# A change to a kernel

A Trainium2 kernel in Tile. Each change is traced through the code before it is run; then its result is given, and at the end why.

## The inputs

From the reference program:

~~~python
D_MODEL = 1024
BATCH = 1
SEQ = 1024
DEPTH = 1
DEC_BATCH = 1
DEC_SEQ = 32
PAST_LEN = 512
CHUNK = 64
MIX_WIDTH = D_MODEL
GLA_WIDTH = MIX_WIDTH // 2
GLA_HEADS = 4
GLA_DV = GLA_WIDTH // GLA_HEADS
GLA_DK = GLA_DV // 2
GLA_KEY_WIDTH = GLA_HEADS * GLA_DK
GLA_RANK = 16
GLA_GATE_TEMP = 16.0
GMLP_WIDTH = MIX_WIDTH - GLA_WIDTH
GMLP_GROUPS = 4
GMLP_GROUP_DIM = GMLP_WIDTH // GMLP_GROUPS
GMLP_CHUNK = 128
D_FF = 4 * D_MODEL
N_IN = 2 * GLA_KEY_WIDTH + 2 * GLA_WIDTH + GLA_RANK + 2 * GMLP_WIDTH
DN_ALPHA = (2 * DEPTH) ** 0.25
DN_BETA = (8 * DEPTH) ** -0.25
LN_EPS = 1e-5
RMS_EPS = 1e-6
kernel_name = "hybrid_gla_gmlp_streaming_encoder_step"
_first_inputs = setup_inputs
_narrow_inputs = setup_inputs
~~~

The reference program's inputs, by name, type and shape:

~~~text
x_prompt: float32 [1, 1024, 1024]
x_sample: float32 [1, 32, 1024]
state_gla: float32 [1, 1, 4, 64, 128]
c_prompt: float32 [1, 1024]
c_sample: float32 [1, 1024]
ln_in_g: float32 [1024]
ln_in_b: float32 [1024]
w_ada: float32 [1, 1024, 6144]
b_ada: float32 [1, 6144]
w_in: float32 [1, 1024, 2576]
w_gate2: float32 [1, 16, 256]
b_gate2: float32 [1, 256]
gla_norm_g: float32 [1, 128]
gmlp_ln_g: float32 [1, 512]
gmlp_ln_b: float32 [1, 512]
w_spatial: float32 [1, 4, 128, 128]
b_spatial: float32 [1, 4, 128]
w_o: float32 [1, 1024, 1024]
b_o: float32 [1, 1024]
ln1_g: float32 [1, 1024]
ln1_b: float32 [1, 1024]
w_up: float32 [1, 1024, 4096]
b_up: float32 [1, 4096]
w_down: float32 [1, 4096, 1024]
b_down: float32 [1, 1024]
ln2_g: float32 [1, 1024]
ln2_b: float32 [1, 1024]
~~~

## The kernel

This version passes the check below. Parts that the changes do not touch are left out, as marked.

~~~python
import math
from contextlib import ExitStack
import numpy as np
import concourse.bacc as _bacc
import concourse.bass as bass
import concourse.tile as tile
from concourse import mybir
from concourse.bass_utils import run_bass_kernel_spmd as _run
F32 = mybir.dt.float32
F32R = mybir.dt.float32r
U32 = mybir.dt.uint32
AF = mybir.ActivationFunctionType
# ... lines 13 to 16 left out
P = 128
D = 1024
T = 1056
KT = 8
ALPHA = 2.0 ** 0.25
LN_EPS = 1e-5
RMS_EPS = 1e-6
GCLAMP = -640.0
RSH = 2.0 ** -16
BLK = [(0, 384), (384, 384), (768, 288)]
WIN = [[(0, 128, 0), (128, 128, 0), (256, 128, 0)],
       [(0, 128, 0), (128, 128, 0), (256, 128, 0)],
       [(0, 128, 0), (128, 128, 0), (256, 32, 1)]]
SEG = [[(0, 384, 0)], [(0, 384, 0)], [(0, 256, 0), (256, 32, 1)]]
# ... lines 31 to 37 left out
U_Q, U_K, U_R, U_ZU, U_V, U_ZV, U_O, U_UP, U_DN, U_ADA = 0, 2, 4, 8, 12, 16, 20, 28, 60, 92
NU = 92 + 48
class Order:
    def __init__(self):
        self.now = 0.0
        self.streams = []
    def add(self, gen, prio):
        s = [prio, self.now, gen, None]
        self.streams.append(s)
        self.streams.sort(key=lambda x: x[0])
        return s
    def run(self, until):
        while until in self.streams:
            best = None
            for s in self.streams:
                if s[3] is not None and not s[3]():
                    continue
                if s[1] <= self.now:
                    best = s
                    break
                if best is None or s[1] < best[1]:
                    best = s
            assert best is not None, "no stream can go on"
            self.now = max(self.now, best[1])
            best[3] = None
            try:
                r = next(best[2])
            except StopIteration:
                self.streams.remove(best)
# ... lines 67 to 72 stand in the diff
def cost(n):
    return max(n / 2.4, 106.0) + 2.0
def build(tc, io):
    nc = tc.nc
    V, S, G, PE, DM = nc.vector, nc.scalar, nc.gpsimd, nc.tensor, nc.sync
    order = Order()
    ctx = ExitStack()
    with ctx:
        ctx.enter_context(tc.manual_schedule())
        cst = ctx.enter_context(tc.tile_pool(name="cst", bufs=1))
        actp = ctx.enter_context(tc.tile_pool(name="actp", bufs=1))
        dram = ctx.enter_context(tc.tile_pool(name="dram", bufs=1, space=DRAM))
# ... lines 85 to 90 stand in the diff
        DM.dma_start(pv, io["pv"])
        ident = cst.tile([P, P], F32, name="ident")
        DM.dma_start(ident, io["ident"])
        mhalf = cst.tile([P, 1], F32, name="mhalf")
        V.memset(mhalf, -0.5)
# ... lines 96 to 98 left out
        def colb(ap, w):
            return ap.rearrange("p (k o) -> p k o", o=1).to_broadcast([P, w, 2])
        def bc2(name, k=0, w=None):
            w = w or PV[name][1]
            return colb(col(name, k, w), w)
        def split(hl, st):
            S.copy(hl[:, 0], st)
            V.tensor_tensor(hl[:, 1], st, hl[:, 0].bitcast(F32), ALU.subtract)
        class Units:
            def __init__(self, us):
                self.us, self.raw, self.hl, self.i = us, [], [], 0
            def ahead(self, nl, ns):
                while len(self.raw) < min(nl, len(self.us)) or len(self.hl) < min(ns, len(self.us)):
                    if len(self.raw) - len(self.hl) < 2 and len(self.raw) < min(nl, len(self.us)):
                        st = wp.tile([P, 1024], F32, tag="wst", name="wst", bufs=2)
                        DM.dma_start(st, io["w"][self.us[len(self.raw)]])
                        self.raw.append(st)
                    else:
                        hl = wp.tile([P, 2, 1024], F32R, tag="whl", name="whl", bufs=3)
                        split(hl, self.raw[len(self.hl)])
                        self.hl.append(hl)
            def get(self, u, n=1):
                assert self.us[self.i] == u, (self.us[self.i], u)
                r0 = self.i
                self.i += n
                self.ahead(r0 + 5, r0 + 3)
                return self.hl[r0:self.i] if n > 1 else self.hl[r0]
# ... lines 126 to 130 left out
        def ada_half(pt, h, units):
            for k in range(KT):
                g = k % 4
                PE.matmul(pt[32 * g:32 * g + 32, 256 * h:256 * h + 256], sc[:, k],
                          units[k // 4][:, 256 * (k % 4):256 * (k % 4) + 256],
                          start=(k < 4), stop=(k >= 4), tile_position=(0, 32 * g))
        def ada_ev(pt, pool, bufs):
            ev = pool.tile([P, 512], F32, tag="ge", name="adaev", bufs=bufs)
            V.tensor_copy(ev, pt)
            return ev
        def ada_fin(ev, t0s):
            tp = mm()
            for t in range(4):
                PE.transpose(tp[:, 128 * t:128 * t + 128], ev[:, 128 * t:128 * t + 128], ident)
            tv = tp.rearrange("p (t g c) -> p t c g", t=4, g=4)
            for h, t0 in enumerate(t0s):
                dst = mod[:, t0:t0 + 2, :]
                V.tensor_reduce(dst, tv[:, 2 * h:2 * h + 2, 0:2, :], AX.X, ALU.add)
                V.tensor_tensor(dst, dst, bc2("b_ada", t0, 2), ALU.add)
        def modc(c, k=0, w=8):
            return mod[:, 8 * c + k:8 * c + k + w, :]
        def vec(name):
            return cst.tile([P, KT, 2], F32, name=name)
        def row_stats(src, n):
# ... lines 155 to 160 left out
            G.tensor_scalar(rs[:n], mv[:n, 1:2], LN_EPS, None, ALU.add)
            G.tensor_tensor(rs[:n], rs[:n], mhalf[:n], ALU.pow)
            nb = sm.tile([P, 1], F32, tag="nb", name="nb")
            V.tensor_scalar(nb[:n], mv[:n, 0:1], rs[:n], -1.0, ALU.mult, ALU.mult)
            return rs, nb
        def turn(tiles, b, k):
            pt = mm()
            for (off, n, _), t in zip(WIN[b], tiles):
                PE.transpose(pt[:, off:off + n], t[:n, 128 * k:128 * k + 128], ident[:n, :n])
# ... lines 170 to 178 stand in the diff
        def fm_mm(pt, hl, act, n, korder, done):
            ks = list(korder)
            for i, k in enumerate(ks):
                for j, (a, b_) in enumerate(PASS):
                    PE.matmul(pt[:, :n], hl[:, a, 128 * k:128 * k + 128], act[:, b_, k, :n],
                              start=(i == 0 and j == 0), stop=(i == 7 and j == 2))
                if i % 2 == 1:
                    if i == 7:
                        done(pt)
                    yield 6 * cost(n), 0
        def fm_tile(hl, act, n, done, korder=range(KT)):
            yield from fm_mm(mm(), hl, act, n, korder, done)
        def tm_part(pt, hls, act, off, n, width, ks):
            per = 1024 // width
            for k in ks:
                hl, kk = hls[k // per], k % per
                for j, (a, b_) in enumerate(PASS):
                    PE.matmul(pt[:n, :width], act[:, a, k, off:off + n],
                              hl[:, b_, width * kk:width * kk + width],
                              start=(k == 0 and j == 0), stop=(k == 7 and j == 2))
# ... lines 199 to 204 stand in the diff
                      + [U_K, U_Q, U_V, U_V + 1, U_K + 1, U_Q + 1, U_V + 2, U_V + 3]
                      + [U_O + m for m in range(8)] * 3 + [U_UP + m for m in range(4)])
        for g in range(7):
            main_units += [U_DN + 4 * g, U_UP + 4 * g + 4, U_DN + 4 * g + 1, U_UP + 4 * g + 5,
                           U_DN + 4 * g + 2, U_DN + 4 * g + 3, U_UP + 4 * g + 6, U_UP + 4 * g + 7]
        main_units += [U_DN + 28 + dp for dp in range(4)] * 3
        wu = Units(main_units)
# ... lines 212 to 236 stand in the diff
                    if not stage:
                        f = actp.tile([P, 2, 1024], F32, tag="fm0", name="st3")
                        stage.extend([f[:, 0], f[:, 1]])
# ... lines 240 to 398 stand in the diff
            wgl = pb.tile([P, KT, 16], F32, name="wgl")
            wg2 = pb.tile([32, 256], F32, name="wg2")
            wgr = pb.tile([P, KT, 32], F32R, name="wgr")
            msk = pb.tile([P, 4, 32], U32, name="msk")
            ones = pb.tile([P, P], F32, name="ones")
            cb_ = pb.tile([P, 3], F32, name="cb")
            glr = [pb.tile([32, BLK[b][1]], F32, name=f"glr{b}") for b in range(3)]
            att_t = [pb.tile([P, 2, 128], F32, name=f"att{i}") for i in range(2)]
            cmp_t = [pb.tile([P, 2, 32], F32, name=f"cmp{i}") for i in range(2)]
            DM.dma_start(wgl, io["w_glr"])
            DM.dma_start(wg2, io["w_g2"])
            DM.dma_start(msk, io["msk"])
            def consts_b():
                V.tensor_copy(wgr[:, :, 0:16], wgl)
                V.tensor_tensor(wgr[:, :, 16:32], wgl, wgr[:, :, 0:16].bitcast(F32), ALU.subtract)
                G.memset(ones, 1.0)
                G.memset(cb_[:, 0:1], 1.0)
                G.memset(cb_[:, 1:2], RMS_EPS * RSH)
                G.memset(cb_[:, 2:3], 0.5 * math.log(RSH))
                for t in att_t + cmp_t:
                    G.memset(t, 0.0)
            class Pair:
                def __init__(self, p):
                    self.p = p
                    self.q, self.k, self.v, self.b, self.dd = [], [], [], [], []
                    self.st = [pb.tile([P, 128], F32, name=f"st{p}{c}") for c in range(2)]
                    DM.dma_start(self.st[1], io["state"][128 * p:128 * p + 128])
                    self.elem = 0
                    self.out = 0
                    self.normed = 0
# ... lines 429 to 447 stand in the diff
                    pt = mm()
                    for k in range(KT):
                        for j in range(2):
                            PE.matmul(pt[:32, :n], wgr[:, k], hT[b][:, j, k, :n], start=(k == 0 and j == 0),
                                      stop=(k == 7 and j == 1))
                    V.tensor_copy(glr[b], pt[:32, :n])
                    yield 16 * cost(n), 0
            def proj_qk(pr, which):
                lst = getattr(pr, which)
                hl = wu.get((U_Q if which == "q" else U_K) + pr.p)
                for b in range(3):
                    n = BLK[b][1]
                    if pr.p and b > 0:
                        yield lambda: prs[0].elem >= 3 * b
                    def done(pt):
                        t = pb.tile([P, 384], F32, tag=which, name=which, bufs=4)
                        if which == "q":
                            S.mul(t[:, :n], pt[:, :n], 0.125)
                        else:
                            S.copy(t[:, :n], pt[:, :n])
                        lst.append(t)
                    yield from fm_tile(hl, hT[b], n, done)
            def proj_v(pr):
                hls = wu.get(U_V + 2 * pr.p, 2)
                for b in range(3):
                    for wi, (off, n, c) in enumerate(WIN[b]):
                        if pr.p:
                            yield lambda: prs[0].out > 3 * b + wi
                        pt = mm()
                        for ks in ((0, 1, 2, 3), (4, 5, 6, 7)):
                            tm_part(pt, hls, hT[b], off, n, 256, ks)
                            if ks[0]:
                                t = pb.tile([P, 256], F32, tag="v", name="v", bufs=9)
                                S.copy(t[:n], pt[:n, :256])
                                pr.v.append(t)
                            yield 12 * cost(256), 0
            def gate(pr):
                p = pr.p
                for b in range(3):
                    n = BLK[b][1]
                    yield lambda: prs[0].elem + prs[1].elem >= 3 * (3 * p + b - 1)
                    pt = mm()
                    PE.matmul(pt[:, :n], wg2[:, 128 * p:128 * p + 128], glr[b], start=True, stop=True)
                    e = tmp384("e")
                    bg = col("b_gate2", p)
                    S.activation(e[:, :n], pt[:, :n], AF.Abs, bias=bg)
                    S.activation(e[:, :n], e[:, :n], AF.Exp, scale=-1.0)
                    S.activation(e[:, :n], e[:, :n], AF.Ln, bias=cb_[:, 0:1])
                    g = tmp384("g")
                    V.tensor_scalar(g[:, :n], pt[:, :n], bg, 0.0, ALU.add, ALU.min)
                    V.tensor_tensor(g[:, :n], g[:, :n], e[:, :n], ALU.subtract)
                    bb = pb.tile([P, 384], F32, tag="b", name="b", bufs=4)
                    for off, w, _ in WIN[b]:
                        V.tensor_tensor_scan(bb[:, off:off + w], ones[:, :w], g[:, off:off + w], 0.0, ALU.mult, ALU.add)
                    dd = pb.tile([P, 2, 384], F32, tag="dd", name="dd", bufs=2)
# ... lines 503 to 505 left out
                    G.tensor_tensor(dv[0][:, :, 1:2], gv[:, :, 1:2], gv[:, :, 1:2], ALU.subtract)
                    G.tensor_scalar(dv[0][:, :, 0:1], gv[:, :, 1:2], -1.0, None, ALU.mult)
                    G.tensor_scalar(dv[0][:, :, 2:3], gv[:, :, 2:3], 1.0, None, ALU.mult)
                    G.tensor_tensor(dv[0][:, :, 3:4], gv[:, :, 2:3], gv[:, :, 3:4], ALU.add)
                    G.tensor_scalar(dd[:, 1, :n], dd[:, 0, :n], -1.0, None, ALU.mult)
                    pr.b.append(bb)
                    pr.dd.append(dd)
                    yield 4 * cost(n), 0
            R16 = 1.0 / 16.0
            LV = (64, 32, 16, 8, 4)
            def elem(pr, b, wi):
                off, w, _ = WIN[b][wi]
# ... lines 518 to 550 left out
            def gram(pr, b, wi, zx):
                off, w, c = WIN[b][wi]
# ... lines 553 to 587 left out
            def outp(pr, b, wi, zx, ak, o):
                off, w, c = WIN[b][wi]
                z, x, el = zx
                att, ks = ak
                vt = pr.v[3 * b + wi]
                st = pr.st[c]
                first = (c == 0 and b == 0 and wi == 0)
                ds = mm()
                for hd in range(2):
                    PE.matmul(ds[64 * hd:64 * hd + 64, :128], ks[:w, 64 * hd:64 * hd + 64],
                              vt[:w, 128 * hd:128 * hd + 128], start=True, stop=True, tile_position=(0, 64 * hd))
                for hd in range(2):
                    ov = o[hd][:, off:off + w]
                    r = slice(64 * hd, 64 * hd + 64)
                    if not first:
                        PE.matmul(ov, st[r], x[r, 3, :w], start=True, stop=False, tile_position=(64 * hd, 0))
                    PE.matmul(ov, vt[:w, 128 * hd:128 * hd + 128], att[:w, hd, :w], start=first, stop=True)
                if first:
                    V.tensor_copy(st, ds[:, :128])
                else:
                    V.scalar_tensor_tensor(st, st, el, ds[:, :128], ALU.mult, ALU.add)
                if c == 1 or (b == 2 and wi == 1):
                    DM.dma_start(io["st_s" if c else "st_p"][128 * pr.p:128 * pr.p + 128], st)
                pr.out += 1
            def gla_norm(pr, b, obs):
                n = BLK[b][1]
                sqs = []
                for hd in range(2):
                    sq = tmp384("sq")
                    S.activation(sq[:, :n], obs[hd][:, :n], AF.Square)
                    sqs.append(sq)
                yield 0, 1500
                for hd in range(2):
                    ob, sq = obs[hd], sqs[hd]
                    ms = mm()
                    PE.matmul(ms[:, :n], ones, sq[:, :n], start=True, stop=True)
# ... lines 624 to 630 stand in the diff
                pr.normed += 1
            def gla(pr):
                nxt = None
                for b in range(3):
                    o = [psb.tile([P, 512], F32, tag="o", name="o", bufs=2) for _ in range(2)]
                    for wi in range(3):
# ... lines 637 to 641 left out
                        w = WIN[b][wi][1]
                        ak = gram(pr, b, wi, zx)
                        j = 3 * b + wi + 1
# ... lines 645 to 649 left out
                        outp(pr, b, wi, zx, ak, o)
                        if wi == 2:
                            n = BLK[b][1]
# ... lines 653 to 661 left out
            def ada_stream():
                for i in range(8):
                    cb = (8, 10, 16, 18, 12, 14, 20, 22)[i]
                    pt = mm()
                    for h in range(2):
# ... lines 667 to 673 left out
                        if h == 1:
                            ev = ada_ev(pt, pb, 1)
# ... lines 676 to 682 left out
            def mod_vectors():
                V.tensor_scalar(G1, modc(2), 1.0, None, ALU.add)
                V.tensor_tensor(gb1, G1, bc2("b_o"), ALU.mult)
                V.scalar_tensor_tensor(a2, modc(4), 1.0, bc2("ln1_g"), ALU.add, ALU.mult)
                V.scalar_tensor_tensor(c2, modc(4), 1.0, bc2("ln1_b"), ALU.add, ALU.mult)
                V.tensor_tensor(c2, c2, modc(3), ALU.add)
                V.tensor_scalar(G2, modc(5), 1.0, None, ALU.add)
                V.tensor_tensor(c3, G2, bc2("b_down"), ALU.mult)
                V.scalar_tensor_tensor(c3, bc2("ln1_b"), ALPHA, c3, ALU.mult, ALU.add)
                V.tensor_scalar(ag1, col("ln1_g", 0, 8), ALPHA, None, ALU.mult)
            mhl, y = [None] * 3, [None] * 3
            KO = (4, 5, 6, 7, 0, 1, 2, 3)
            def mix_split(b):
                yield lambda: prs[1].normed > b
                t = actp.tile([P, 2, KT, BLK[b][1]], F32R, tag=f"act{b}", name=f"mhl{b}")
                for k in KO:
                    S.copy(t[:, 0, k], mix[b][:, k])
                    V.tensor_tensor(t[:, 1, k], mix[b][:, k], t[:, 0, k].bitcast(F32), ALU.subtract)
                    yield 0, 500
                mhl[b] = t
                y[b] = actp.tile([P, KT, BLK[b][1]], F32, tag=f"fm{b}", name=f"y{b}")
            def out_proj(b, pool):
                yield lambda: mhl[b] is not None
                s0, n = BLK[b]
                for m in range(KT):
                    hl = wu.get(U_O + m)
                    bt = pool.tile([P, 384], F32, tag="tmp", name="bt", bufs=3)
                    DM.dma_start(bt[:, :n], base[m, :, s0:s0 + n])
                    def done(pt):
                        for off, w, c in SEG[b]:
                            S.activation(y[b][:, m, off:off + w], pt[:, off:off + w], AF.Identity,
                                         scale=G1[:, m, c:c + 1], bias=gb1[:, m, c:c + 1])
# ... lines 715 to 723 stand in the diff
                yield from proj_qk(prs[0], "k")
                yield from proj_qk(prs[0], "q")
                order.add(gla(prs[0]), 2)
                yield from proj_v(prs[0])
                yield from proj_qk(prs[1], "k")
                yield from proj_qk(prs[1], "q")
                order.add(gate(prs[1]), 1)
                g1 = order.add(gla(prs[1]), 3)
                yield from proj_v(prs[1])
                yield lambda: ada_done[0] == 8
                mod_vectors()
                for b in range(3):
                    order.add(mix_split(b), 4)
                yield from out_proj(0, pb)
                yield lambda: mhl[2] is not None
            m = order.add(main_b(), 6)
            order.add(ada_stream(), 5)
            order.run(m)
        with tc.tile_pool(name="pd", bufs=1, reuse_waits="tile") as pd, \
                tc.tile_pool(name="psd", bufs=1, space=PSUM, reuse_waits="tile") as psd:
            cur["ps"], cur["mm"] = psd, 8
            h2, acc = [None] * 3, [None] * 3
            def to_rows(src, off, n):
                pts = []
                for hf in range(2):
                    pt = mm()
                    for kk in range(4):
                        PE.transpose(pt[:n, 128 * kk:128 * kk + 128], src[:, 4 * hf + kk, off:off + n], ident)
                    pts.append(pt)
                rs, nb = row_stats([pt[:n] for pt in pts], n)
                t = pd.tile([P, D], F32, tag="row", name="row", bufs=4)
                for hf in range(2):
                    S.activation(t[:n, 512 * hf:512 * hf + 512], pts[hf][:n], AF.Identity, scale=rs[:n], bias=nb[:n])
                return t
            def norm1(b):
                tl = []
                for off, n, _ in WIN[b]:
                    tl.append(to_rows(y[b], off, n))
                    yield 900, 3000
                yield 0, 2500
                h2b = actp.tile([P, 2, KT, BLK[b][1]], F32R, tag=f"act{b}", name=f"h2{b}")
                accb = actp.tile([P, KT, BLK[b][1]], F32, tag=f"fm{b}", name=f"acc{b}")
                for k in range(KT):
                    pt = turn(tl, b, k)
                    tmp = pd.tile([P, 384], F32, tag="tmp", name="t2", bufs=3)
                    split_affine(h2b, pt, k, b, a2, c2, tmp)
# ... lines 770 to 775 left out
            def up_tile(hl, m, f, b):
                s0, n = BLK[b]
                def done(pt):
                    t = pd.tile([P, 384], F32, tag="tmp", name="rl", bufs=3)
                    S.activation(t[:, :n], pt[:, :n], AF.Relu, bias=col("b_up", m))
                    V.tensor_tensor(t[:, :n], t[:, :n], t[:, :n], ALU.mult)
                    S.copy(f[:, 0, s0:s0 + n], t[:, :n])
                    V.tensor_tensor(f[:, 1, s0:s0 + n], t[:, :n], f[:, 0, s0:s0 + n].bitcast(F32), ALU.subtract)
# ... lines 784 to 787 left out
            def up(m, fs):
                hl = wu.get(U_UP + m)
# ... lines 790 to 793 left out
            def down(g, dp, fs, bs):
                hl = wu.get(U_DN + 4 * g + dp)
# ... lines 796 to 857 left out
def _units(i):
    w_in, w_o = _np(i["w_in"])[0], _np(i["w_o"])[0]
    w_up, w_dn, w_ada = _np(i["w_up"])[0], _np(i["w_down"])[0], _np(i["w_ada"])[0]
    def fm(w):
# ... lines 862 to 870 left out
    return np.ascontiguousarray(np.concatenate(parts, 0))
def _pv(i):
    cols = []
    for n, (_, w) in PV.items():
        a = _np(i[{"c_p": "c_prompt", "c_s": "c_sample"}.get(n, n)]).reshape(w, 128)
        cols.append(a.T)
    return np.ascontiguousarray(np.concatenate(cols, 1))
def _masks():
    j = np.arange(128)[:, None] % 32
    t = np.arange(32)[None, :]
    m = np.zeros((128, 4, 32), np.uint32)
# ... lines 882 to 885 left out
def kernel(**i):
    f = lambda a: np.ascontiguousarray(a)
    w_in = _np(i["w_in"])[0]
    wg2 = _np(i["w_gate2"])[0]
    ins = {
        "x": f(np.concatenate([_np(i["x_prompt"])[0], _np(i["x_sample"])[0]], 0)),
        "w": _units(i),
        "pv": _pv(i),
        "ident": np.eye(128, dtype=np.float32),
        "w_glr": f(w_in[:, 1536:1552].reshape(8, 128, 16).transpose(1, 0, 2)),
        "w_g2": f(np.concatenate([wg2, wg2], 0)),
        "gmlp_g": f(_np(i["gmlp_ln_g"])),
        "gmlp_b": f(_np(i["gmlp_ln_b"])),
        "b_sp": f(_np(i["b_spatial"]).reshape(1, 512)),
        "wsT": f(_np(i["w_spatial"])[0].transpose(2, 0, 1)),
        "trilT": f(np.triu(np.ones((128, 128), np.float32))),
        "msk": _masks(),
        "state": f(_np(i["state_gla"]).reshape(256, 128)),
# ... lines 904 to 906 left out
    outs = {"y_p": (1024, D), "y_s": (32, D), "st_p": (256, 128), "st_s": (256, 128), "v_s": (32, 512)}
    nc = _bacc.Bacc("TRN2", target_bir_lowering=False, num_devices=1)
    io, arrays = {}, {}
    for n, a in ins.items():
        arrays[f"in_{n}_dram"] = a
        io[n] = nc.dram_tensor(f"in_{n}_dram", a.shape, mybir.dt.from_np(a.dtype), kind="ExternalInput").ap()
    for k, (n, s) in enumerate(outs.items()):
        io[n] = nc.dram_tensor(f"out_{k}_dram", s, F32, kind="ExternalOutput").ap()
    with tile.TileContext(nc) as tc:
        build(tc, io)
    r = _run(nc, [arrays], core_ids=[0])
    g = [r.results[0][f"out_{k}_dram"] for k in range(len(outs))]
    return (g[0].reshape(1, 1024, D), g[1].reshape(1, 32, D), g[2].reshape(1, 1, 4, 64, 128),
            g[3].reshape(1, 1, 4, 64, 128), g[4].reshape(1, 1, 32, 512))
~~~

## The check

Each version is built for the chip and then run in the instruction-level simulator with its race detector on. The run must end, and the outputs must be finite and agree with the reference within bounds. A version can fail by a data race, a semaphore race, a deadlock, NaN or inf, wrong values, a read of memory that it has not written, or a refusal by the build. The simulator fills memory that was never written with NaN and refuses most reads of bytes that still belong to an earlier tile. Tile gives a tile its slot at its first write; tiles of one tag take their slots in the order in which the code first writes them, while other ready work may be reordered; a deadlock over slots is found when the kernel is built. The race detector takes semaphore waits and drains, with what follows from them, as order. Queue order serves between TensorE's matmuls and transposes, except in the row-tile case below; on another engine it does not order a compute instruction's write after an earlier compute instruction's read, whatever the distance. It also counts as data races, when nothing orders them, two engines on one PSUM bank and 32-partition quadrant, reads included; two matmuls from different row tiles of one tiling mode into one bank and quadrant; and two Pool instructions in which different Q7 cores both read or both write the same 16 partitions, the cores being counted from each operand's start partition. A wait on an engine's compute instruction covers its earlier compute instructions. Most reads of SBUF or PSUM bytes last written under another tensor's name are refused, padding included.

## Change 1, to the kernel above

~~~diff
--- before.py
+++ after.py
@@ -67,6 +67,8 @@
                 continue
             if callable(r):
                 best[3] = r
+            elif isinstance(r, float):
+                best[1] = max(self.now, r)
             else:
                 self.now += r[0]
                 best[1] = self.now + r[1]
@@ -85,6 +87,7 @@
         sm = ctx.enter_context(tc.tile_pool(name="sm", bufs=4))
         wp = ctx.enter_context(tc.tile_pool(name="wp", bufs=1))
         cur = {}
+        bufs_of = {"t1": 2, "tmp": 3}
         def mm():
             return cur["ps"].tile([P, 512], F32, tag="mm", name="mm", bufs=cur["mm"])
         pv = cst.tile([P, NPV], F32, name="pv")
@@ -170,9 +173,11 @@
             return pt
         def split_affine(dst, pt, k, b, av, cv, tmp):
             for off, n, c in SEG[b]:
-                a_, c_ = av[:, k, c:c + 1], cv[:, k, c:c + 1]
-                S.activation(dst[:, 0, k, off:off + n], pt[:, off:off + n], AF.Identity, scale=a_, bias=c_)
-                V.tensor_scalar(tmp[:, off:off + n], pt[:, off:off + n], a_, c_, ALU.mult, ALU.add)
+                V.tensor_scalar(tmp[:, off:off + n], pt[:, off:off + n], av[:, k, c:c + 1], cv[:, k, c:c + 1],
+                                ALU.mult, ALU.add)
+            for off, n, c in SEG[b]:
+                S.activation(dst[:, 0, k, off:off + n], pt[:, off:off + n], AF.Identity,
+                             scale=av[:, k, c:c + 1], bias=cv[:, k, c:c + 1])
             n = BLK[b][1]
             G.tensor_tensor(dst[:, 1, k, :n], tmp[:, :n], dst[:, 0, k, :n].bitcast(F32), ALU.subtract)
         PASS = ((0, 0), (0, 1), (1, 0))
@@ -199,6 +204,19 @@
         hT = [actp.tile([P, 2, KT, BLK[b][1]], F32R, tag=f"act{b}", name=f"hT{b}") for b in range(3)]
         mix = [None] * 3
         base = dram.tile([KT, P, T], F32, name="base")
+        def proj_act(u0, ms, func, pool, tag):
+            for m in ms:
+                hl = wu.get(u0 + m)
+                for b in range(3):
+                    n = BLK[b][1]
+                    def done(pt):
+                        if func == AF.Gelu:
+                            ge = pool.tile([P, 384], F32, tag=tag, name="gu", bufs=bufs_of[tag])
+                            S.activation(ge[:, :n], pt[:, :n], func)
+                            V.tensor_tensor(mix[b][:, 4 + m], mix[b][:, 4 + m], ge[:, :n], ALU.mult)
+                        else:
+                            S.activation(mix[b][:, m], pt[:, :n], func)
+                    yield from fm_tile(hl, hT[b], n, done)
         a1, c1 = vec("a1"), vec("c1")
         ag, ab = cst.tile([P, KT], F32, name="ag"), cst.tile([P, KT], F32, name="ab")
         main_units = ([U_ZU + m for m in range(4)] + [U_R + m for m in range(4)]
@@ -212,25 +230,31 @@
         with tc.tile_pool(name="pa", bufs=1, reuse_waits="tile") as pa, \
                 tc.tile_pool(name="psa", bufs=1, space=PSUM, reuse_waits="tile") as psa:
             cur["ps"], cur["mm"] = psa, 8
-            xs = {}
-            def load_x(b, wi):
+            xs, at = {}, {}
+            sent = [0.0]
+            def loaded(key, nbytes):
+                sent[0] = max(sent[0], order.now) + nbytes / 290.0
+                at[key] = sent[0] + 3000.0
+            def load_x(b, wi, t):
                 off, n, _ = WIN[b][wi]
-                t = pa.tile([P, D], F32, tag="x", name="x", bufs=5)
                 s0 = BLK[b][0] + off
                 DM.dma_start(t[:n], io["x"][s0:s0 + n])
                 xs[b, wi] = t
+                loaded(("x", b, wi), n * 4096)
+            def x_tile():
+                return pa.tile([P, D], F32, tag="x", name="x", bufs=5)
             def norm_x(b, wi):
                 n, t = WIN[b][wi][1], xs[b, wi]
                 rs, nb = row_stats([t[:n, 0:512], t[:n, 512:1024]], n)
                 S.activation(t[:n], t[:n], AF.Identity, scale=rs[:n], bias=nb[:n])
-            stage = []
             f0 = actp.tile([P, 3, 1024], F32, tag="fm0", name="st0")
             f1 = actp.tile([P, 3, 1024], F32, tag="fm1", name="st1")
             f2 = actp.tile([P, 2, 1024], F32, tag="fm2", name="st2")
-            stage += [f0[:, i] for i in range(3)] + [f1[:, i] for i in range(3)] + [f2[:, i] for i in range(2)]
+            stage = [f0[:, i] for i in range(3)] + [f1[:, i] for i in range(3)] + [f2[:, i] for i in range(2)]
             for _ in range(3):
                 t = wp.tile([P, 2, 1024], F32, tag="whl", name="wst2", bufs=3)
                 stage += [t[:, 0], t[:, 1]]
+            ua, zraw, zvw = [], [], []
             def load_ada(kp):
                 r = []
                 for i, (cb, j) in enumerate(((4 + kp, 0), (4 + kp, 1), (kp, 0), (kp, 1))):
@@ -240,159 +264,160 @@
                     t = stage.pop(0)
                     DM.dma_start(t, io["w"][U_ADA + 2 * cb + j])
                     r.append(t)
-                return r
-            zraw = []
+                ua.append(r)
+                loaded(("ada", kp), 4 * 524288)
             def load_zv(i):
                 st = wp.tile([P, 1024], F32, tag="wst", name="wst", bufs=2)
                 DM.dma_start(st, io["w"][U_ZV + i])
                 zraw.append(st)
-            zvw = []
-            def split_zv(i):
-                hl = pa.tile([P, 2, 1024], F32R, tag="zvw", name="zvw", bufs=4)
-                split(hl, zraw[i])
-                zvw.append(hl)
+                loaded(("zv", i), 524288)
+            load_x(0, 0, x_tile())
+            load_ada(0)
+            load_x(0, 1, x_tile())
+            load_x(0, 2, x_tile())
+            load_zv(0)
+            load_ada(1)
+            load_zv(1)
+            load_x(1, 0, x_tile())
+            load_ada(2)
+            load_zv(2)
+            load_x(1, 1, x_tile())
+            load_ada(3)
+            load_zv(3)
+            wsT = pa.tile([P, 4, 128], F32, name="wsT")
+            DM.dma_start(wsT, io["wsT"])
+            tril = pa.tile([P, 128], F32, name="tril")
+            DM.dma_start(tril, io["trilT"])
+            gl_g = pa.tile([P, 512], F32, name="gl_g")
+            gl_b = pa.tile([P, 512], F32, name="gl_b")
+            DM.dma_start(gl_g, io["gmlp_g"].to_broadcast([P, 512]))
+            DM.dma_start(gl_b, io["gmlp_b"].to_broadcast([P, 512]))
+            bsp = pa.tile([P, 4, 128], F32, name="bsp")
+            DM.dma_start(bsp, io["b_sp"].to_broadcast([P, 512]).rearrange("p (g i) -> p g i", g=4))
+            loaded("consts", 10 * 131072)
+            def x_late():
+                yield lambda: adak[0] >= 3
+                for a_, b_ in (((1, 2), (2, 0)), ((2, 1), (2, 2))):
+                    t = wp.tile([P, 2, 1024], F32, tag="whl", name="xw", bufs=3)
+                    load_x(*a_, t[:, 0])
+                    load_x(*b_, t[:, 1])
             V.tensor_scalar(ag, col("ln_in_g", 0, 8), ALPHA, None, ALU.mult)
             V.tensor_scalar(ab, col("ln_in_b", 0, 8), ALPHA, None, ALU.mult)
-            def ada_first(kp, units):
-                pt = mm()
-                ada_half(pt, 0, units[0:2])
-                ada_half(pt, 1, units[2:4])
-                return ada_ev(pt, pa, 3)
-            def ada_first2(kp, ev):
-                ada_fin(ev, (8 + 2 * kp, 2 * kp))
-                k = 2 * kp
-                r = slice(k, k + 2)
-                V.scalar_tensor_tensor(a1[:, r], modc(1, k, 2), 1.0, bc2("ln_in_g", k, 2), ALU.add, ALU.mult)
-                V.scalar_tensor_tensor(c1[:, r], modc(1, k, 2), 1.0, bc2("ln_in_b", k, 2), ALU.add, ALU.mult)
-                V.tensor_tensor(c1[:, r], c1[:, r], modc(0, k, 2), ALU.add)
-            def to_h(b, k):
-                n_ = BLK[b][1]
-                pt = turn([xs[b, wi] for wi in range(3)], b, k)
-                tmp = pa.tile([P, 384], F32, tag="t1", name="t1", bufs=2)
-                split_affine(hT[b], pt, k, b, a1, c1, tmp)
-                bs = pa.tile([P, 384], F32, tag="bs", name="bs", bufs=2)
-                S.activation(bs[:, :n_], pt[:, :n_], AF.Identity, scale=ag[:, k:k + 1], bias=ab[:, k:k + 1])
-                DM.dma_start(base[k, :, BLK[b][0]:BLK[b][0] + n_], bs[:, :n_])
-            load_x(0, 0)
-            ua = [load_ada(0)]
-            load_x(0, 1)
-            load_x(0, 2)
-            load_zv(0)
-            ua.append(load_ada(1))
-            load_zv(1)
-            norm_x(0, 0)
-            evs = ada_first(0, ua[0])
-            norm_x(0, 1)
-            norm_x(0, 2)
-            split_zv(0)
-            ua.append(load_ada(2))
-            load_zv(2)
-            ada_first2(0, evs)
-            to_h(0, 0)
-            to_h(0, 1)
-            zp = [mm() for _ in range(3)]
-            for kp in range(4):
-                if kp < 3:
-                    evs = ada_first(kp + 1, ua[kp + 1])
-                    split_zv(kp + 1)
-                for wi in range(3):
-                    tm_part(zp[wi], zvw, hT[0], 128 * wi, 128, 512, (2 * kp,))
-                if kp < 3:
-                    ada_first2(kp + 1, evs)
-                    if kp == 0:
-                        ua.append(load_ada(3))
-                        load_zv(3)
-                        load_x(1, 0)
-                        load_x(1, 1)
-                        wsT = pa.tile([P, 4, 128], F32, name="wsT")
-                        DM.dma_start(wsT, io["wsT"])
-                        tril = pa.tile([P, 128], F32, name="tril")
-                        DM.dma_start(tril, io["trilT"])
-                        gl_g = pa.tile([P, 512], F32, name="gl_g")
-                        gl_b = pa.tile([P, 512], F32, name="gl_b")
-                        DM.dma_start(gl_g, io["gmlp_g"].to_broadcast([P, 512]))
-                        DM.dma_start(gl_b, io["gmlp_b"].to_broadcast([P, 512]))
-                        bsp = pa.tile([P, 4, 128], F32, name="bsp")
-                        DM.dma_start(bsp, io["b_sp"].to_broadcast([P, 512]).rearrange("p (g i) -> p g i", g=4))
-                for wi in range(3):
-                    tm_part(zp[wi], zvw, hT[0], 128 * wi, 128, 512, (2 * kp + 1,))
-                if kp < 3:
-                    to_h(0, 2 * kp + 2)
-                    to_h(0, 2 * kp + 3)
-            V.tensor_tensor(wsT, wsT, tril.rearrange("p (o i) -> p o i", o=1).to_broadcast([P, 4, 128]), ALU.mult)
-            mix[:] = [actp.tile([P, KT, BLK[b][1]], F32, tag=f"fm{b}", name=f"mix{b}") for b in range(3)]
+            adak, hk, xn = [0], [0, 0, 0], {}
+            def ada_first():
+                for kp in range(4):
+                    yield at["ada", kp]
+                    pt = mm()
+                    ada_half(pt, 0, ua[kp][0:2])
+                    ada_half(pt, 1, ua[kp][2:4])
+                    ev = ada_ev(pt, pa, 3)
+                    yield 2050, 900
+                    ada_fin(ev, (8 + 2 * kp, 2 * kp))
+                    k = 2 * kp
+                    r = slice(k, k + 2)
+                    V.scalar_tensor_tensor(a1[:, r], modc(1, k, 2), 1.0, bc2("ln_in_g", k, 2), ALU.add, ALU.mult)
+                    V.scalar_tensor_tensor(c1[:, r], modc(1, k, 2), 1.0, bc2("ln_in_b", k, 2), ALU.add, ALU.mult)
+                    V.tensor_tensor(c1[:, r], c1[:, r], modc(0, k, 2), ALU.add)
+                    yield 450, 0
+                    adak[0] = kp + 1
+            def x_rows():
+                for b in range(3):
+                    for wi in range(3):
+                        yield lambda: ("x", b, wi) in at
+                        yield at["x", b, wi]
+                        norm_x(b, wi)
+                        yield 0, 500
+                        xn[b, wi] = 1
+            def zv_split():
+                for i in range(4):
+                    yield at["zv", i]
+                    hl = pa.tile([P, 2, 1024], F32R, tag="zvw", name="zvw", bufs=4)
+                    split(hl, zraw[i])
+                    zvw.append(hl)
+                yield at["consts"]
+                V.tensor_tensor(wsT, wsT, tril.rearrange("p (o i) -> p o i", o=1).to_broadcast([P, 4, 128]), ALU.mult)
+            def to_h():
+                for b in range(3):
+                    yield lambda: all((b, wi) in xn for wi in range(3))
+                    n_ = BLK[b][1]
+                    if b:
+                        yield 0, 2500
+                    for k in range(KT):
+                        yield lambda: adak[0] > k // 2
+                        pt = turn([xs[b, wi] for wi in range(3)], b, k)
+                        tmp = pa.tile([P, 384], F32, tag="t1", name="t1", bufs=2)
+                        split_affine(hT[b], pt, k, b, a1, c1, tmp)
+                        bs = pa.tile([P, 384], F32, tag="bs", name="bs", bufs=2)
+                        S.activation(bs[:, :n_], pt[:, :n_], AF.Identity, scale=ag[:, k:k + 1], bias=ab[:, k:k + 1])
+                        DM.dma_start(base[k, :, BLK[b][0]:BLK[b][0] + n_], bs[:, :n_])
+                        yield 3 * 110, 900
+                        hk[b] = k + 1
+            mixed = [0]
+            def mix_tiles():
+                if not mixed[0]:
+                    mixed[0] = 1
+                    mix[:] = [actp.tile([P, KT, BLK[b][1]], F32, tag=f"fm{b}", name=f"mix{b}") for b in range(3)]
             def zv_rows(pt, b, off, n, c):
                 ge = pa.tile([P, 512], F32, tag="ge", name="ge", bufs=3)
                 S.activation(ge[:n], pt[:n], AF.Gelu)
                 rs, nb = row_stats([ge[:n]], n)
                 V.tensor_scalar(ge[:n], ge[:n], rs[:n], nb[:n], ALU.mult, ALU.add)
                 G.tensor_tensor(ge[:n], ge[:n], gl_g[:n], ALU.mult)
-                G.tensor_tensor(ge[:n], ge[:n], gl_b[:n], ALU.add)
+                V.tensor_tensor(ge[:n], ge[:n], gl_b[:n], ALU.add)
                 if c:
                     DM.dma_start(io["v_s"], ge[:n])
                 return ge
             def zv_mix(ge, b, off, n):
+                mix_tiles()
                 sp = mm()
                 for g in range(4):
                     PE.matmul(sp[:, 128 * g:128 * g + n], ge[:n, 128 * g:128 * g + 128], wsT[:n, g, :n],
                               start=True, stop=True)
                 V.tensor_tensor(mix[b][:, 4:8, off:off + n],
                                 sp.rearrange("p (g i) -> p g i", g=4)[:, :, :n], bsp[:, :, :n], ALU.add)
-            xdone = {}
-            spat, started = [0], [0]
+            spat = [0]
             def zv_tail(pt, b, wi):
                 off, n, c = WIN[b][wi]
-                yield lambda: started[0] - spat[0] < 3
-                started[0] += 1
                 ge = zv_rows(pt, b, off, n, c)
                 yield 0, 7000
                 zv_mix(ge, b, off, n)
+                yield 900, 0
                 spat[0] += 1
-                yield 900, 0
-            nzv = [0]
             def zv_main():
-                for wi in range(3):
-                    nzv[0] += 1
-                    order.add(zv_tail(zp[wi], 0, wi), 1)
+                zp = [mm() for _ in range(3)]
+                for k in range(KT):
+                    yield lambda: hk[0] > k and len(zvw) > k // 2
+                    if k % 2 == 0:
+                        yield 0, 1000
+                    for wi in range(3):
+                        tm_part(zp[wi], zvw, hT[0], 128 * wi, 128, 512, (k,))
+                        if k == 7:
+                            order.add(zv_tail(zp[wi], 0, wi), 1)
+                        yield 3 * cost(512), 0
                 for b in (1, 2):
                     for wi, (off, n, c) in enumerate(WIN[b]):
-                        yield lambda: xdone.get(b) and nzv[0] - spat[0] < 2
                         pt = mm()
                         for k in range(0, KT, 2):
+                            yield lambda: hk[b] > k + 1
                             tm_part(pt, zvw, hT[b], off, n, 512, (k, k + 1))
                             if k == 6:
-                                nzv[0] += 1
                                 order.add(zv_tail(pt, b, wi), 1)
                             yield 6 * cost(512), 0
+                yield lambda: spat[0] >= 7
+                yield from proj_act(U_ZU, (0,), AF.Gelu, pa, "t1")
                 yield lambda: spat[0] == 9
-            def x_stream():
-                norm_x(1, 0)
-                norm_x(1, 1)
-                load_x(1, 2)
-                load_x(2, 0)
-                load_x(2, 1)
-                yield 0, 3000
-                norm_x(1, 2)
-                yield 0, 3500
-                for k in range(KT):
-                    to_h(1, k)
-                    yield 3 * 115, 600
-                xdone[1] = 1
-                load_x(2, 2)
-                norm_x(2, 0)
-                yield 0, 3000
-                norm_x(2, 1)
-                yield 0, 3000
-                norm_x(2, 2)
-                yield 0, 4000
-                for k in range(KT):
-                    to_h(2, k)
-                    yield 3 * 115, 700
-                xdone[2] = 1
+            def prefetch():
+                yield lambda: hk[2] == 8
                 wu.ahead(2, 2)
             m = order.add(zv_main(), 5)
-            order.add(x_stream(), 0)
+            order.add(x_rows(), -2)
+            order.add(ada_first(), -1)
+            order.add(x_late(), -1)
+            order.add(zv_split(), 0)
+            order.add(to_h(), 2)
+            order.add(prefetch(), 3)
             order.run(m)
+            mix_tiles()
         with tc.tile_pool(name="pb", bufs=1, reuse_waits="tile") as pb, \
                 tc.tile_pool(name="psb", bufs=1, space=PSUM, reuse_waits="tile") as psb:
             cur["ps"], cur["mm"] = psb, 4
@@ -429,19 +454,6 @@
             prs = [Pair(0), Pair(1)]
             def tmp384(name):
                 return pb.tile([P, 384], F32, tag="tmp", name=name, bufs=3)
-            def proj_act(u0, func):
-                for m in range(4):
-                    hl = wu.get(u0 + m)
-                    for b in range(3):
-                        n = BLK[b][1]
-                        def done(pt):
-                            if func == AF.Gelu:
-                                ge = tmp384("ge")
-                                S.activation(ge[:, :n], pt[:, :n], func)
-                                V.tensor_tensor(mix[b][:, 4 + m], mix[b][:, 4 + m], ge[:, :n], ALU.mult)
-                            else:
-                                S.activation(mix[b][:, m], pt[:, :n], func)
-                        yield from fm_tile(hl, hT[b], n, done)
             def proj_glr():
                 for b in range(3):
                     n = BLK[b][1]
@@ -624,7 +636,12 @@
                     S.activation(sq[:, :n], ms[:, :n], AF.Ln, scale=RSH / 128, bias=cb_[:, 1:2])
                     S.activation(sq[:, :n], sq[:, :n], AF.Exp, scale=-0.5, bias=cb_[:, 2:3])
                     mx = mix[b][:, 2 * pr.p + hd]
+                    nw = tmp384("nw")
+                    V.scalar_tensor_tensor(nw[:, :n], ms[:, :n], 128 * RMS_EPS, sq[:, :n], ALU.add, ALU.mult)
+                    V.tensor_tensor(nw[:, :n], nw[:, :n], sq[:, :n], ALU.mult)
                     G.tensor_tensor(mx, mx, sq[:, :n], ALU.mult)
+                    V.tensor_scalar(nw[:, :n], nw[:, :n], -0.5 / 128, 1.5, ALU.mult, ALU.add)
+                    G.tensor_tensor(mx, mx, nw[:, :n], ALU.mult)
                     V.scalar_tensor_tensor(mx, ob[:, :n], col("gla_norm_g", 0), mx, ALU.mult, ALU.mult)
                     yield 4 * cost(n), 0
                 yield 0, 2000
@@ -715,9 +732,9 @@
                         G.tensor_tensor(y[b][:, m], y[b][:, m], bt[:, :n], ALU.add)
                     yield from fm_tile(hl, mhl[b], n, done, KO)
             def main_b():
-                yield from proj_act(U_ZU, AF.Gelu)
+                yield from proj_act(U_ZU, (1, 2, 3), AF.Gelu, pb, "tmp")
                 consts_b()
-                yield from proj_act(U_R, AF.Silu)
+                yield from proj_act(U_R, range(4), AF.Silu, pb, "tmp")
                 S.preload_act_table_set("natural_log_exp_and_others")
                 yield from proj_glr()
                 order.add(gate(prs[0]), 1)
~~~

### Trace

1. Hunks in order.
- `Order.run`: a float yield sets an absolute ready time.
- `bufs_of` names tags `t1` and `tmp`.
- `split_affine`: the DVE reads now precede the ACT reads of `pt`.
- `proj_act` moves out of the pb block and takes a pool and a tag.
- Phase a: all loads but those of `x_late`, `prefetch` and the `proj_act` in `zv_main` are issued first (tags `x` 5, `wst` 2, `fm0..2`, `whl` 3). `x_late` puts x rows into `whl`. Streams `ada_first`, `x_rows`, `zv_split`, `to_h` and `prefetch` replace straight code. The `started` and `nzv` guards go; `mix` is made lazily. One add moves from Pool to DVE.
- `gla_norm`: a new `nw` tile (tag `tmp`, bufs 3) with three DVE operations and one Pool operation.
- `main_b`: ZU unit 0 moves to phase a.

2. Load times, with `sent` growing by bytes/290 and 3000 added: x00 4808, ada0 12039, x02 15655, zv0 17463, ada1 24694, zv1 26502, x10 28310, ada2 35541, zv2 37349, x11 39157, ada3 46388, zv3 48196, consts 52716.

3. Slots in the load list. `stage` holds 3+3+2+6 = 14 pieces and 16 are needed, so `load_ada(3)` makes `st3` on `fm0` before the kp0 matmuls that read `f0` appear in the code. `load_zv(2)` is the third `wst` tile, written before `split(hl, zraw[0])` appears. Both sync-queue writes therefore wait for later code. If queues keep order separately, can this cycle? kp0 needs only earlier loads; split 0 is emitted near 17463, while `norm_x(1, 1)`, which needs a load behind zv2, comes at 39157. Split 1 comes near 26.7 us. `to_h(0, 2)`, whose `bs` waits for a base store queued behind every load, needs `adak > 1`, so at least 28.1 us. No cycle across queues; a builder that followed one global order would stop here.

4. `x_late` waits `adak[0] >= 3`: the two `xw` tiles take the first two `whl` slots, both read by kp2 alone. `prefetch` waits `hk[2] == 8` before `wu.ahead(2, 2)`, so the third slot (kp3) and the first `xw` are finished with. For `(2, 2)` only 32 rows are written and only `t[:n]` is read. Closed.

5. Tag `ge`, 3 slots, guard removed. The three b=0 tails start together and mix 7000 later. The first b=1 tail needs `hk[1] == 8`, at least 2500 + 8·1230 = 12340 after `hk[0] == 8`; later windows are 4·1292 = 5168 apart. The times leave at most three tails in flight.

6. Early `proj_act` reads `mix[2]`; could window 8 still be unwritten? Its tail emits `zv_rows` at T8+1292 and mixes at T8+8292. The b=2 `done` is emitted after 3888+3888+2196 = 9972 from T8+1292, that is T8+11264. The tail has priority 1 against 5, so `zv_mix` comes first. `wsT` is masked at 52716, before any mix. `main_units` positions still match: unit 0 here, 1 to 3 in `main_b`.

7. `split_affine`: ACT and DVE reads of one bank are ordered by Tile's bank tracking, as before. The moved add has SBUF operands only, and `gl_b` is loaded before it.

8. Newton step values: `sq` is (ms/128+eps)^-1/2; `nw` becomes 1.5 − 0.5·(ms+128 eps)/128·sq². The formula is right. `ms` is the only PSUM input of its DVE instruction; the Pool operands are all SBUF.

9. Slots of pb's `tmp`, bufs 3. `gla_norm` writes `sq` for both heads, then `yield 0, 1500`, then the new `nw`. Who else holds the tag? `out_proj(0, pb)` writes `bt` before `fm_tile` and reads it only in `done`: `G.tensor_tensor(y[b][:, m], y[b][:, m], bt[:, :n], ALU.add)`. It starts once `mhl[0]` exists, needing of pair 1's norms only `prs[1].normed > 0`; windows b=1 and b=2 of pair 1 may still be running at higher priority. `main_b` then waits for `mhl[2]`, which shows that this overlap is intended. During it, `bt`, `sq0` and `sq1` fill exactly three slots.

10. The fourth tile, `nw`, then waits. `sq0` is still read by the `nw` operations themselves, and `sq1` by head 1 later. The remaining candidate is `bt`, released by the Pool add in `done`. Emitted earlier on Pool is `G.tensor_tensor(mx, mx, nw[:, :n], ALU.mult)`, which needs `nw`. The Trainium skill states that the GpSimd queue is strict FIFO. If that queue is also filled in code order, `nw` waits for `bt`, `bt` for the later Pool add, and that add for the Pool multiply by `nw`: a cycle. If `done` runs during the 1500 pause, the next `m` writes a new `bt` in code before `nw`, and the count is the same.

11. Could the old code meet this? Its three tiles fit, and its Pool multiply needed only `sq`. A second route: if `gate` emits `e` and `g` between the squares and `nw`, `g` waits for `sq0` while the DVE readers of `sq0` stand behind it. `gla`'s scheduling lines are left out, so how often either overlap occurs is not printed. Whether `manual_schedule` lets the Pool add pass the blocked multiply is not printed either; its name and the hand-made `Order` point to code order.

12. Ranking: values, first reads and operand rules close. The riskiest new item is `nw` on a three-slot tag already filled by `bt` and two `sq`; no printed line keeps `out_proj(0)` away from a norm. Next are the early `wst` and `fm0` writes before their slots' readers. Both point to a slot deadlock found at the build; the remaining doubt is how far ready work may be reordered.

Verdict before the run: it deadlocks (chance of passing: 39 in 100).

### Result

The version deadlocked.

~~~text
DeadlockException: Deadlock detected!
Tile wst_4867 (needed by I-4868, InstDMACopy from kernel.py::117) is waiting for a slot of tag 'wst' (without tag= or offset=, a tile's tag is its name) of pool 'wp' (bufs=2); all of that tag's slots are held by wst_4701, wst_4706.
Tile nw_4799 (needed by I-4800, InstTensorScalarPtr from kernel.py::640) is waiting for a slot of tag 'tmp' of pool 'pb' (bufs=3); all of that tag's slots are held by bt_4708, sq_4735, sq_4737.
Tile mm_4878 (needed by I-4879, InstMatmult from kernel.py::609) is waiting for a slot of tag 'mm' (without tag= or offset=, a tile's tag is its name) of pool 'psb' (bufs=4); all of that tag's slots are held by mm_4710, mm_4795, mm_4806, mm_4871.
If the tiles on a line above must be live at the same time, raise bufs= for their tag or give some of them another tag.
  line 932, in kernel: with tile.TileContext(nc) as tc:
~~~

## Trying a fix

Steps 9 and 10 found it: nw_4799 waits for tag tmp (bufs=3), held by bt_4708, sq_4735 and sq_4737. The wst and mm lines appear to be its consequences. The repair can do without a fourth slot; ms and sq can hold the step's intermediates without extra SBUF.

~~~diff
--- before.py
+++ after.py
@@ -637,10 +637,9 @@
                     S.activation(sq[:, :n], sq[:, :n], AF.Exp, scale=-0.5, bias=cb_[:, 2:3])
                     mx = mix[b][:, 2 * pr.p + hd]
-                    nw = tmp384("nw")
-                    V.scalar_tensor_tensor(nw[:, :n], ms[:, :n], 128 * RMS_EPS, sq[:, :n], ALU.add, ALU.mult)
-                    V.tensor_tensor(nw[:, :n], nw[:, :n], sq[:, :n], ALU.mult)
+                    V.scalar_tensor_tensor(ms[:, :n], ms[:, :n], 128 * RMS_EPS, sq[:, :n], ALU.add, ALU.mult)
+                    V.tensor_tensor(ms[:, :n], ms[:, :n], sq[:, :n], ALU.mult)
                     G.tensor_tensor(mx, mx, sq[:, :n], ALU.mult)
-                    V.tensor_scalar(nw[:, :n], nw[:, :n], -0.5 / 128, 1.5, ALU.mult, ALU.add)
-                    G.tensor_tensor(mx, mx, nw[:, :n], ALU.mult)
+                    V.tensor_scalar(sq[:, :n], ms[:, :n], -0.5 / 128, 1.5, ALU.mult, ALU.add)
+                    G.tensor_tensor(mx, mx, sq[:, :n], ALU.mult)
                     V.scalar_tensor_tensor(mx, ob[:, :n], col("gla_norm_g", 0), mx, ALU.mult, ALU.mult)
                     yield 4 * cost(n), 0
~~~

The norm again takes only two tmp slots beside bt, and its yields are unchanged. The VectorE writes to ms are fp32 with one PSUM input each; Pool reads only SBUF. Overwriting sq waits for the first Pool multiply, an ordinary tracked dependency. ms is held slightly longer, but all its readers stand before the next yield. A later fault, hidden because the build stopped, is the main remaining risk. Chance of passing: 80 in 100.

The patched version passed the check.

The run confirms that the norm fits `tmp` with three slots; the patched version was not run on a chip. The patch cures the fault and keeps the Newton step. It gives up an overlap: the VectorE write of the correction into `sq` now waits for the first Pool multiply to read it, and `ms` stays in use through that write. No run tested the in-place writes to `ms` apart from the reuse of `sq`. The second route of step 11 stays open in the patched code: if `gate` wrote `e` and `g` during the norm's pause, `g` would wait for a slot of `sq` whose VectorE readers stand behind it. The passing run shows only that the order built here does not meet it.

## Why change 1 failed

The rule, from the message, is that a tile with no free slot waits until a holder is released. It becomes a deadlock when every holder's last reader stands behind an instruction that needs the new tile. Before the change one `bt` and two `sq` filled the three slots of `tmp`, and the norm asked for no further tile of `tmp` after its pause.

On a chip. The build stops while the instructions are being ordered, so no program exists and nothing reaches a chip.

The trace in hindsight. The forecast was right, by steps 9 and 10. Step 10 closed the cycle through Pool alone; the message does not name the Pool link.

Step 5 is false where it says the b=0 tails "start together": `zv_main` yields `3 * cost(512)` after each, so they are added about 646 apart. Nothing followed from it.

The last sentence of step 10 is too strong. After `done`, `fm_mm` yields `6 * cost(n)` before the next `m` writes its `bt`, and a norm whose pause ends in that time goes first by its priority, so `nw` can come before the new `bt`; after the last `m` there is no new `bt` from that stream. The deadlock reported does not rest on this case.

Step 12's second fault, the early `wst` and `fm0` writes, did not occur: the patched version leaves those loads as they were, and it passed. Step 11 left open how often the overlap of `out_proj` with a norm occurs; the result settles that it does occur.

To carry over. When a change adds a tile to a shared tag, count every holder that interleaved streams can keep live at that point, and ask whether every holder's last reader is issued behind an instruction that needs the new tile.
